# Retimed pooled-projection steps for the first token half in the hand-ordered schedule of a pool-mixer DiT block

A Trainium2 kernel in Tile, reviewed for correctness before it was run.

## The reference

~~~python
import jax, jax.numpy as jnp
from jax import lax
import numpy as np
D_MODEL = 1024
BATCH = 1
SEQ = 1024
DEPTH = 1
CTX_LEN = 256
GRID_W = 64
N_MIXERS = 3
ALPHA = (2 * DEPTH) ** 0.25
BETA = (8 * DEPTH) ** -0.25
LN_EPS = 1e-6
RMS_EPS = 1e-6
N_MOD = 6
FFN_HIDDEN = -(-8 * D_MODEL // (3 * 256)) * 256
POOL_WINDOWS = (2, 4, 8, 16)
N_POOL_GROUPS = len(POOL_WINDOWS)
POOL_GROUP_DIM = D_MODEL // N_POOL_GROUPS
HGRN_HEAD_DIM = 128
HGRN_HEADS = D_MODEL // HGRN_HEAD_DIM
HGRN_CHUNK = 64
NA_HEAD_DIM = 64
NA_HEADS = D_MODEL // NA_HEAD_DIM
NA_ROWS = 8
NA_COLS = 16
NA_QBLOCK = 16
NA_KBAND = 32
N_POOL_LAYERS = len(range(0, DEPTH, N_MIXERS))
N_HGRN_LAYERS = len(range(1, DEPTH, N_MIXERS))
N_NA_LAYERS = len(range(2, DEPTH, N_MIXERS))
kernel_name = 'hybrid_pool_hgrn2_natten_dit_trunk'
def layer_norm(x, g, b):
    xf = x.astype(jnp.float32)
    mu = jnp.mean(xf, axis=-1, keepdims=True)
    var = jnp.mean(jnp.square(xf - mu), axis=-1, keepdims=True)
    return ((xf - mu) * lax.rsqrt(var + LN_EPS) * g + b).astype(x.dtype)
def swiglu(h, w_in, w_out):
    gt, up = jnp.split(h @ w_in, 2, axis=-1)
    return (jax.nn.silu(gt) * up) @ w_out
def centred_window_mean(h, w):
    L = h.shape[1]
    lo = w // 2
    hi = w - 1 - lo
    t = np.arange(L)
    start = np.clip(t - lo, 0, L)
    end = np.clip(t + hi + 1, 0, L)
    hf = h.astype(jnp.float32)
    cs = jnp.concatenate([jnp.zeros_like(hf[:, :1]), jnp.cumsum(hf, axis=1)], axis=1)
    cnt = jnp.asarray((end - start).astype(np.float32))
    return ((cs[:, end] - cs[:, start]) / cnt[None, :, None]).astype(h.dtype)
def multiscale_pool(h, w_group, scale):
    B, L, D = h.shape
    outs = []
    for g, w in enumerate(POOL_WINDOWS):
        hg = h[..., g * POOL_GROUP_DIM:(g + 1) * POOL_GROUP_DIM]
        outs.append(centred_window_mean(hg, w) - hg)
    p = jnp.stack(outs, axis=2)
    y = jnp.einsum('blgc,gcd->blgd', p, w_group).reshape(B, L, D)
    return y * scale
def pool_mixer(hx, hc, w_group, scale, need_ctx):
    ox = multiscale_pool(hx, w_group, scale)
    oc = multiscale_pool(hc, w_group, scale) if need_ctx else None
    return ox, oc
def chunk_gated_scan(q, k, v, log_f, s0):
    B, H, L, DK = q.shape
    DV = v.shape[-1]
    C = HGRN_CHUNK
    n = L // C
    def chunks(a):
        return jnp.moveaxis(a.reshape(B, H, n, C, a.shape[-1]), 2, 0)
    lower = jnp.asarray(np.tril(np.ones((C, C), dtype=bool)))
    def step(s, inp):
        q_c, k_c, v_c, g_c = inp
        b = jnp.cumsum(g_c, axis=2)
        rel = jnp.where(lower[:, :, None], b[:, :, :, None, :] - b[:, :, None, :, :], -jnp.inf)
        a = jnp.einsum('bhtd,bhsd,bhtsd->bhts', q_c, k_c, jnp.exp(rel))
        o = jnp.einsum('bhts,bhse->bhte', a, v_c) + jnp.einsum('bhtd,bhde->bhte', q_c * jnp.exp(b), s)
        b_end = b[:, :, -1:, :]
        s_new = jnp.exp(b_end)[:, :, 0, :, None] * s + jnp.einsum('bhsd,bhse->bhde', k_c * jnp.exp(b_end - b), v_c)
        return s_new, o
    s_fin, o = lax.scan(step, s0, (chunks(q), chunks(k), chunks(v), chunks(log_f)))
    o = jnp.moveaxis(o, 0, 2).reshape(B, H, L, DV)
    return o, s_fin
def hgrn2_mixer(hx, hc, w_in, lb_fwd, lb_bwd, norm_w, w_out, need_ctx):
    def heads(a):
        B_, L_, _ = a.shape
        return a.reshape(B_, L_, HGRN_HEADS, HGRN_HEAD_DIM).transpose(0, 2, 1, 3).astype(jnp.float32)
    def project(h):
        q, v, zf, zb, g = jnp.split(h @ w_in, 5, axis=-1)
        return heads(jax.nn.silu(q)), heads(v), heads(zf), heads(zb), g
    def gate(z, lb):
        lb = lb.reshape(HGRN_HEADS, 1, HGRN_HEAD_DIM)
        f = lb + (1.0 - lb) * jax.nn.sigmoid(z)
        return 1.0 - f, jnp.log(f)
    def flip(a):
        return jnp.flip(a, axis=2)
    qx, vx, zfx, zbx, gx = project(hx)
    qc, vc, zfc, zbc, gc = project(hc)
    s0 = jnp.zeros((hc.shape[0], HGRN_HEADS, HGRN_HEAD_DIM, HGRN_HEAD_DIM), jnp.float32)
    kcf, lcf = gate(zfc, lb_fwd)
    kxf, lxf = gate(zfx, lb_fwd)
    oc_f, sc_f = chunk_gated_scan(qc, kcf, vc, lcf, s0)
    ox_f, _ = chunk_gated_scan(qx, kxf, vx, lxf, sc_f)
    kcb, lcb = gate(zbc, lb_bwd)
    kxb, lxb = gate(zbx, lb_bwd)
    oc_b, sc_b = chunk_gated_scan(flip(qc), flip(kcb), flip(vc), flip(lcb), s0)
    ox_b, _ = chunk_gated_scan(flip(qx), flip(kxb), flip(vx), flip(lxb), sc_b)
    def readout(o, g, dtype):
        B_, H_, L_, E_ = o.shape
        o = o * lax.rsqrt(jnp.mean(o * o, axis=-1, keepdims=True) + RMS_EPS)
        o = o.transpose(0, 2, 1, 3).reshape(B_, L_, H_ * E_).astype(dtype)
        return (o * norm_w * jax.nn.silu(g)) @ w_out
    ox = readout(ox_f + flip(ox_b), gx, hx.dtype)
    oc = readout(oc_f + flip(oc_b), gc, hc.dtype) if need_ctx else None
    return ox, oc
def na_mixer(hx, hc, w_qkv, rpb, w_out, need_ctx):
    B, L, D = hx.shape
    rows = L // GRID_W
    kr = min(NA_ROWS, rows)
    scale = NA_HEAD_DIM ** -0.5
    def qkv(h):
        B_, L_, _ = h.shape
        z = (h @ w_qkv).reshape(B_, L_, 3, NA_HEADS, NA_HEAD_DIM)
        return [jnp.moveaxis(z[:, :, m], 1, 2) for m in range(3)]
    qx, kx, vx = qkv(hx)
    qc, kc, vc = qkv(hc)
    def grid(a):
        return a.reshape(B, NA_HEADS, rows, GRID_W, NA_HEAD_DIM)
    qg, kg, vg = grid(qx), grid(kx), grid(vx)
    n_cb = GRID_W // NA_QBLOCK
    qcol = np.arange(GRID_W).reshape(n_cb, NA_QBLOCK)
    band_start = np.clip(np.arange(n_cb) * NA_QBLOCK - NA_COLS // 2, 0, GRID_W - NA_KBAND)
    kcol = band_start[:, None] + np.arange(NA_KBAND)
    win_start = np.clip(qcol - NA_COLS // 2, 0, GRID_W - NA_COLS)
    col_ok = (kcol[:, None, :] >= win_start[:, :, None]) & (kcol[:, None, :] < win_start[:, :, None] + NA_COLS)
    dcol_idx = np.clip(kcol[:, None, :] - qcol[:, :, None] + NA_COLS - 1, 0, 2 * NA_COLS - 2)
    col_ok = jnp.asarray(col_ok)
    n_loc = kr * NA_KBAND
    def row_block(r):
        rs = jnp.clip(r - kr // 2, 0, rows - kr)
        q_r = lax.dynamic_index_in_dim(qg, r, axis=2, keepdims=False)
        k_r = lax.dynamic_slice_in_dim(kg, rs, kr, axis=2)[:, :, :, kcol]
        v_r = lax.dynamic_slice_in_dim(vg, rs, kr, axis=2)[:, :, :, kcol]
        q_b = q_r.reshape(B, NA_HEADS, n_cb, NA_QBLOCK, NA_HEAD_DIM)
        s_loc = jnp.einsum('bhjqd,bhajkd->bhjqak', q_b, k_r).astype(jnp.float32) * scale
        drow = rs + jnp.arange(kr) - r + NA_ROWS - 1
        bias = rpb[:, drow][:, :, dcol_idx].transpose(0, 2, 3, 1, 4)
        s_loc = jnp.where(col_ok[:, :, None, :], s_loc + bias.astype(jnp.float32), -jnp.inf)
        s_loc = s_loc.reshape(B, NA_HEADS, n_cb, NA_QBLOCK, n_loc)
        s_ctx = jnp.einsum('bhjqd,bhmd->bhjqm', q_b, kc).astype(jnp.float32) * scale
        p = jax.nn.softmax(jnp.concatenate([s_loc, s_ctx], axis=-1), axis=-1).astype(vx.dtype)
        p_loc = p[..., :n_loc].reshape(B, NA_HEADS, n_cb, NA_QBLOCK, kr, NA_KBAND)
        o = jnp.einsum('bhjqak,bhajke->bhjqe', p_loc, v_r) + jnp.einsum('bhjqm,bhme->bhjqe', p[..., n_loc:], vc)
        return o.reshape(B, NA_HEADS, GRID_W, NA_HEAD_DIM)
    o = lax.map(row_block, jnp.arange(rows))
    ox = o.transpose(1, 0, 3, 2, 4).reshape(B, L, D) @ w_out
    oc = None
    if need_ctx:
        s = jnp.einsum('bhqd,bhkd->bhqk', qc, kc).astype(jnp.float32) * scale
        pc = jax.nn.softmax(s, axis=-1).astype(vc.dtype)
        occ = jnp.einsum('bhqk,bhkd->bhqd', pc, vc)
        oc = occ.transpose(0, 2, 1, 3).reshape(hc.shape[0], hc.shape[1], D) @ w_out
    return ox, oc
def setup_inputs(seed: int = 0) -> dict:
    key = jax.random.key(seed)
    ks = jax.random.split(key, 20)
    D = D_MODEL
    F = FFN_HIDDEN
    GD = POOL_GROUP_DIM
    def nrm(k, shape, s):
        return jax.random.normal(k, shape, jnp.float32) * s
    return {
        'x': nrm(ks[0], (BATCH, SEQ, D), 1.0),
        'c': nrm(ks[1], (BATCH, D), 1.0),
        'ctx': nrm(ks[2], (BATCH, CTX_LEN, D), 1.0),
        'c_ctx': nrm(ks[3], (D,), 1.0),
        'mod_w': nrm(ks[4], (DEPTH, D, N_MOD * D), 0.5 * D ** -0.5),
        'mod_b': nrm(ks[5], (DEPTH, N_MOD * D), 0.02),
        'ln_g': 1.0 + nrm(ks[6], (DEPTH, 2, D), 0.02),
        'ln_b': nrm(ks[7], (DEPTH, 2, D), 0.02),
        'ffn_w_in': nrm(ks[8], (DEPTH, D, 2 * F), D ** -0.5),
        'ffn_w_out': nrm(ks[9], (DEPTH, F, D), BETA * F ** -0.5),
        'pool_w': nrm(ks[10], (N_POOL_LAYERS, N_POOL_GROUPS, GD, GD), BETA * GD ** -0.5),
        'pool_scale': 1.0 + nrm(ks[11], (N_POOL_LAYERS, D), 0.02),
        'hgrn_w_in': nrm(ks[12], (N_HGRN_LAYERS, D, 5 * D), D ** -0.5),
        'hgrn_lb_logits': 1.0 + nrm(ks[13], (2, DEPTH, D), 0.02),
        'hgrn_norm_w': 1.0 + nrm(ks[14], (N_HGRN_LAYERS, D), 0.02),
        'hgrn_w_out': nrm(ks[15], (N_HGRN_LAYERS, D, D), BETA * D ** -0.5),
        'na_w_qkv': nrm(ks[16], (N_NA_LAYERS, D, 3 * D), D ** -0.5),
        'na_rpb': nrm(ks[17], (N_NA_LAYERS, NA_HEADS, 2 * NA_ROWS - 1, 2 * NA_COLS - 1), 0.02),
        'na_w_out': nrm(ks[18], (N_NA_LAYERS, D, D), BETA * D ** -0.5),
    }
def reference(x, c, ctx, c_ctx, mod_w, mod_b, ln_g, ln_b, ffn_w_in, ffn_w_out,
              pool_w, pool_scale, hgrn_w_in, hgrn_lb_logits, hgrn_norm_w, hgrn_w_out,
              na_w_qkv, na_rpb, na_w_out):
    p_lb = jax.nn.softmax(hgrn_lb_logits.astype(jnp.float32), axis=1)
    lower_bounds = jnp.cumsum(p_lb, axis=1) - p_lb[:, :1]
    s_c = jax.nn.silu(c)
    s_cc = jax.nn.silu(c_ctx)
    for i in range(DEPTH):
        last = i == DEPTH - 1
        kind = i % N_MIXERS
        j = i // N_MIXERS
        mod_x = s_c @ mod_w[i] + mod_b[i]
        mod_c = s_cc @ mod_w[i] + mod_b[i]
        sh1, sc1, g1, sh2, sc2, g2 = jnp.split(mod_x[:, None, :], N_MOD, axis=-1)
        csh1, csc1, cg1, csh2, csc2, cg2 = jnp.split(mod_c, N_MOD, axis=-1)
        hx = x * (1.0 + sc1) + sh1
        hc = ctx * (1.0 + csc1) + csh1 if (kind != 0 or not last) else None
        if kind == 0:
            ox, oc = pool_mixer(hx, hc, pool_w[j], pool_scale[j], not last)
        elif kind == 1:
            ox, oc = hgrn2_mixer(hx, hc, hgrn_w_in[j], lower_bounds[0, i], lower_bounds[1, i],
                                 hgrn_norm_w[j], hgrn_w_out[j], not last)
        else:
            ox, oc = na_mixer(hx, hc, na_w_qkv[j], na_rpb[j], na_w_out[j], not last)
        x = layer_norm(ALPHA * x + g1 * ox, ln_g[i, 0], ln_b[i, 0])
        x = layer_norm(ALPHA * x + g2 * swiglu(x * (1.0 + sc2) + sh2, ffn_w_in[i], ffn_w_out[i]),
                       ln_g[i, 1], ln_b[i, 1])
        if not last:
            ctx = layer_norm(ALPHA * ctx + cg1 * oc, ln_g[i, 0], ln_b[i, 0])
            ctx = layer_norm(ALPHA * ctx + cg2 * swiglu(ctx * (1.0 + csc2) + csh2, ffn_w_in[i], ffn_w_out[i]),
                             ln_g[i, 1], ln_b[i, 1])
    return x
_drawn_inputs = setup_inputs
def setup_inputs(seed=0):
    import zlib
    import numpy as np
    out = dict(_drawn_inputs(seed))
    spreads = {}
    factors = {'mod_b': 4.471, 'pool_scale': 8.0}
    for name, (base, spread) in spreads.items():
        noise = np.random.default_rng([zlib.crc32(name.encode()), seed]).standard_normal(out[name].shape)
        drawn = base * np.exp(spread * noise) if base else spread * noise
        out[name] = __import__('jax').numpy.asarray(drawn.astype(out[name].dtype))
    for name, factor in factors.items():
        out[name] = (out[name] * factor).astype(out[name].dtype)
    return out
~~~

## The kernel before

This version read memory that it had not written, or went out of bounds:

~~~text
RuntimeError: Attempt to read data for sbuf tensor wpsh0_89 (id: 29) accessed memory that's uninitialized
~~~

~~~python
from contextlib import ExitStack
import numpy as np
import concourse.bass as bass
import concourse.tile as tile
from concourse import mybir
from concourse._compat import with_exitstack
from concourse.masks import make_identity
F32 = mybir.dt.float32
F32R = mybir.dt.float32r
ACT = mybir.ActivationFunctionType
ALU = mybir.AluOpType
P = 128
D = 1024
T = 1024
F = 2816
KT = D // P
TT = T // P
NF = F // P
HALF = 512
ALPHA = 2.0**0.25
LN_EPS = 1e-6
WINDOWS = (2, 4, 8, 16)
REACH = 8
STAGES = 4
BAND = P + 2 * REACH
SH1, SC1, G1, SH2, SC2, G2 = range(6)
ORDER = ((1, 2, 3, 4), (5, 6, 7, 0))
def pool_constants():
    t = np.arange(T)
    mid = np.zeros((P, 4, BAND), np.float32)
    halo = np.zeros((P, 4, 2, 2 * REACH), np.float32)
    sums = np.zeros((P, 2, 4), np.float32)
    edge = np.zeros((P, 4, 2, REACH), np.float32)
    for g, w in enumerate(WINDOWS):
        lo, hi = w // 2, w - 1 - w // 2
        start, end = np.clip(t - lo, 0, T), np.clip(t + hi + 1, 0, T)
        m = np.zeros((T, T), np.float64)
        for i in t:
            m[i, start[i] : end[i]] = 1.0 / (end[i] - start[i])
        m -= np.eye(T)
        m = m.astype(np.float32)
        b = 3 * P
        mid[:, g] = m[b - REACH : b + P + REACH, b : b + P].T
        for half in range(2):
            r = 2 * REACH * half
            halo[r : r + REACH, g, half, :REACH] = m[b : b + REACH, b - REACH : b].T
            halo[r + REACH : r + 2 * REACH, g, half, REACH:] = m[b - REACH : b, b : b + REACH].T
        s = m.astype(np.float64).sum(1)
        sums[:, 0, g], sums[:, 1, g] = s[:P], s[T - P :]
        edge[:, g, 0] = m[T - REACH :, T - P :].T
        edge[:, g, 1] = m[:REACH, :P].T
    return np.concatenate([q.reshape(P, -1) for q in (mid, halo, edge, sums)], 1)
N_MID, N_HALO, N_EDGE, N_SUMS = 4 * BAND, 4 * 4 * REACH, 4 * 2 * REACH, 8
@with_exitstack
def trunk_kernel(ctx: ExitStack, tc: tile.TileContext, x, c, mod_w, mod_b, ln_g, ln_b, ffn_w_in, ffn_w_out,
                 pool_w, pool_scale, consts, out):
    nc = tc.nc
    keep = ctx.enter_context(tc.tile_pool(name="keep", bufs=1))
    ring = ctx.enter_context(tc.tile_pool(name="ring", bufs=1))
    psum = ctx.enter_context(tc.tile_pool(name="psum", bufs=4, space=bass.MemoryType.PSUM))
    dram = ctx.enter_context(tc.tile_pool(name="dram", bufs=1, space=bass.MemoryType.DRAM))
    def slot(tag, name, bufs, dt=F32, shape=(P, 1024)):
        return ring.tile(list(shape), dt, tag=tag, name=name, bufs=bufs)
    def stage(name, shape=(P, 1024)):
        return slot("stg", name, STAGES, F32, shape)
    def row(name, shape=(P, 1024)):
        return slot("row", name, 3, F32, shape)
    def half_row(name):
        return slot("tmp", name, 4, F32, (P, HALF))
    def wh_slot(name, dt=F32R, shape=(P, 4, 256)):
        return slot("wh", name, 6, dt, shape)
    def wl_slot(name, dt=F32R, shape=(P, 4, 256)):
        return slot("wl", name, 6, dt, shape)
    def bank(name, tag="pm"):
        return psum.tile([P, HALF], F32, tag=tag, name=name, bufs=4)
    def small(name, shape, bufs=1, tag=None):
        return keep.tile(list(shape), F32, tag=tag or name, name=name, bufs=bufs)
    def mm3(ps, lh, ll, rh, rl, first, last):
        nc.tensor.matmul(ps, lh, rh, start=first, stop=False)
        nc.tensor.matmul(ps, lh, rl, start=False, stop=False)
        nc.tensor.matmul(ps, ll, rh, start=False, stop=last)
    def split(hi, lo, src):
        nc.scalar.copy(hi, src)
        nc.vector.tensor_tensor(lo, src, hi.bitcast(F32), ALU.subtract)
    plan = []
    def at(when, do, *args):
        plan.append((when, len(plan), do, args))
    def carry_out():
        with tc.manual_schedule():
            for _, _, do, args in sorted(plan, key=lambda p: p[:2]):
                do(*args)
        plan.clear()
    tiles = {}
    staged = []
    def at_staged(until, do, *args):
        free = [t for t, _ in staged[-1:]] + [t for _, t in staged[-STAGES:][:1] if len(staged) >= STAGES]
        when = max(free, default=1.5) + 0.01
        staged.append((when, until))
        at(when, do, *args)
    def load(key, make, src):
        t = tiles[key] = make()
        nc.sync.dma_start(t, src)
    rows = small("rows", (72, P))
    cols = small("cols", (P, 72))
    ident = small("ident", (P, P))
    ones = small("ones", (P, P))
    eps = small("eps", (P, 1))
    s_col = small("s_col", (P, KT))
    s_wide = small("s_wide", (P, P))
    cst = small("consts", (P, N_MID + N_HALO + N_EDGE + N_SUMS))
    mid = cst[:, :N_MID].rearrange("p (g t) -> p g t", g=4)
    halo_band = cst[:32, N_MID : N_MID + N_HALO].rearrange("p (g h t) -> p g h t", g=4, h=2)
    edge = cst[:, N_MID + N_HALO : N_MID + N_HALO + N_EDGE].rearrange("p (g e t) -> p g e t", g=4, e=2)
    row_sum = cst[:, N_MID + N_HALO + N_EDGE :].rearrange("p (e g) -> p e g", e=2)
    def fill_constants():
        make_identity(nc, ident)
        nc.gpsimd.memset(ones, 1.0)
        nc.gpsimd.memset(eps, LN_EPS)
    def end_band():
        for at_, src in ((slice(0, P), mid[:, :, :P]), (slice(P, P + REACH), edge[:, :, 0])):
            nc.gpsimd.tensor_scalar(ends[:, :, at_], src, 1.0, None, ALU.mult)
    def vector_rows(a, b, src):
        nc.sync.dma_start(rows[a:b, :], src.rearrange("(j p) -> j p", p=P))
    def to_columns():
        ps = bank("ps_cols")
        nc.tensor.transpose(ps[:, :72], rows, ident[:72, :72])
        nc.vector.tensor_copy(cols, ps[:, :72])
        nc.scalar.activation(s_col, cols[:, 0:8], ACT.Silu)
        nc.scalar.activation(small("root", (P, 1)), eps, ACT.Sqrt)
        nc.gpsimd.tensor_scalar(s_wide, ones, s_col[:, KT - 1 : KT], None, ALU.mult)
    xr = [slot(f"xr{i}", f"x{i}", 1) for i in range(TT)]
    halo = wl_slot("halo", F32, (32, D))
    ends = row("ends", (P, 4, P + REACH))
    HALO_ROWS = ((P, 5 * P), (5 * P, P))
    def load_x(i):
        nc.sync.dma_start(xr[i], x[i * P : (i + 1) * P, :])
    def load_halo():
        for half, (before, after) in enumerate(HALO_ROWS):
            r = 2 * REACH * half
            nc.sync.dma_start(halo[r : r + REACH, :], x[before - REACH : before, :])
            nc.sync.dma_start(halo[r + REACH : r + 2 * REACH, :], x[after : after + REACH, :])
    at(0, fill_constants)
    at(0.1, nc.sync.dma_start, cst, consts)
    at(0.15, end_band)
    at(0.2, load_x, 1)
    at(0.3, vector_rows, 0, 8, c[0])
    at(0.4, vector_rows, 8, 56, mod_b)
    at(0.5, vector_rows, 56, 64, ln_g[0])
    at(0.6, vector_rows, 64, 72, ln_b[0])
    at(0.7, load_halo)
    for n, i in enumerate((2, 3, 4, 5, 6, 7, 0)):
        at(0.8 + 0.01 * n, load_x, i)
    at(3.6, to_columns)
    def half_pair(half, name, dt=F32R, shape=(P, KT, HALF)):
        return [slot(f"h{q}{half}", f"{name}_{q}{half}", 1, dt, shape) for q in "hl"]
    pt = [half_pair(half, "pt") for half in range(2)]
    def pool_spans(half):
        def inner(s, a, b, skip):
            return (s, a, b, lambda g: mid[:, g, skip : skip + b - a])
        if half == 0:
            return [inner(1, 0, P + REACH, REACH), inner(2, P - REACH, 2 * P + REACH, 0),
                    inner(3, 2 * P - REACH, 3 * P + REACH, 0), inner(4, 3 * P - REACH, HALF, 0)]
        return [inner(5, 0, P + REACH, REACH), inner(6, P - REACH, 2 * P + REACH, 0),
                (7, 2 * P - REACH, 3 * P, lambda g: ends[:, g, :]),
                (0, 3 * P, 3 * P + REACH, lambda g: edge[:, g, 1, :]), inner(0, 3 * P + REACH, HALF, 2 * REACH)]
    pt_bank = {}
    def pool_inner(half, ct, n):
        s, a, b, rhs = pool_spans(half)[n]
        if n == 0:
            pt_bank[half, ct] = bank(f"ps_pt{half}_{ct}", "pm" if ct % 2 else "pj")
        nc.tensor.matmul(pt_bank[half, ct][:, a:b], xr[s][:, ct * P : (ct + 1) * P], rhs(ct // 2),
                         start=n == 0, stop=False, skip_group_check=True)
    def pool_outer(half, ct):
        ps = pt_bank[half, ct].rearrange("p (a b) -> p a b", b=REACH)[:, 0 :: HALF // REACH - 1, :]
        nc.tensor.matmul(ps, halo[:, ct * P : (ct + 1) * P],
                         halo_band[:, ct // 2, half, :].rearrange("p (a b) -> p a b", b=REACH),
                         start=False, stop=True, skip_group_check=True)
    def pool_split(half, ct):
        split(pt[half][0][:, ct, :], pt[half][1][:, ct, :], pt_bank.pop((half, ct)))
    for n in range(4):
        for ct in range(KT):
            at(5 + 2 * n + ct * 0.25, pool_inner, 0, ct, n)
    for ct in range(KT):
        at(13 + ct * 0.25, pool_outer, 0, ct)
        at(13.1 + ct * 0.6, pool_split, 0, ct)
        for n in range(5):
            at(14.5 + ct * 1.3, pool_inner, 1, ct, n)
        at(14.5 + ct * 1.3, pool_outer, 1, ct)
        at(16 + ct * 1.3, pool_split, 1, ct)
    def accumulate(acc, w, k, first):
        if first:
            nc.vector.tensor_scalar(acc, w, s_col[:, k : k + 1], None, ALU.mult)
        else:
            nc.vector.scalar_tensor_tensor(acc, w, s_col[:, k : k + 1], acc, ALU.mult, ALU.add)
    def mod_start(j, seeded):
        acc = tiles["acc", j] = row(f"acc{j}")
        if seeded:
            nc.gpsimd.memset(acc, 0.0)
            nc.sync.dma_start(acc[0:1, :], mod_b[j * D : (j + 1) * D].rearrange("(o d) -> o d", o=1))
    def mod_add(j, k, first):
        accumulate(tiles["acc", j], tiles.pop(("mw", j, k)), k, first)
    def mod_load(j, k):
        load(("mw", j, k), lambda: mod_tile(j, k), mod_w[k * P : (k + 1) * P, j * D : (j + 1) * D])
    def mod_tile(j, k):
        if j == SC1 or j == G1 and k >= STAGES:
            return (wh_slot, wl_slot)[(k + (j == SC1)) % 2](f"mw{j}_{k}", F32, (P, 1024))
        return stage(f"mw{j}_{k}")
    def mod_sum(j, seeded, starts, loads, adds):
        at(starts, mod_start, j, seeded)
        for k in range(KT):
            if loads[k] is None:
                at_staged(adds[k], mod_load, j, k)
            else:
                at(loads[k], mod_load, j, k)
            if k < KT - 1:
                at(adds[k], mod_add, j, k, k == 0 and not seeded)
    def bias_col(j):
        return cols[:, 8 + j * KT : 8 + (j + 1) * KT]
    def mod_col(j, plus, dst):
        acc, last = tiles.pop(("acc", j)), tiles.pop(("mw", j, KT - 1))
        ps = bank(f"ps_col{j}")
        for src, by in ((acc, ones[:, 0:1]), (last, s_col[:, KT - 1 : KT])):
            for n in range(KT):
                nc.tensor.matmul(ps[:, n : n + 1], src[:, n * P : (n + 1) * P], by, start=src is acc and n == 0,
                                 stop=src is last and n == KT - 1, skip_group_check=True)
        nc.vector.scalar_tensor_tensor(dst, ps[:, :KT], plus, bias_col(j), ALU.add, ALU.add)
    def over_partitions(pairs, name):
        banks = [bank(f"ps_{name}_{h}") for h in range(2)]
        for n, (by, src) in enumerate(pairs):
            for h, ps in enumerate(banks):
                nc.tensor.matmul(ps, by, src[:, column_half(h)], start=n == 0, stop=n == len(pairs) - 1)
        return banks
    def mod_row(j):
        return over_partitions([(ones, tiles.pop(("acc", j))), (s_wide, tiles.pop(("mw", j, KT - 1)))], f"row{j}")
    def column_half(h):
        return slice(h * HALF, (h + 1) * HALF)
    def load_pool_w(j, w):
        tiles["wp", j] = w
        nc.sync.dma_start(w, pool_w[2 * j : 2 * j + 2].rearrange("g (k p) d -> p (g k) d", p=P))
    sc1 = small("sc1", (P, KT))
    mod_sum(SC1, False, 1, [1.1] * KT, [19 + 1.45 * k for k in range(KT)])
    at(29, mod_col, SC1, 1.0, sc1)
    at(1.2, lambda: load_pool_w(0, wh_slot("wp0", F32)))
    at(1.2, lambda: load_pool_w(1, wl_slot("wp1", F32)))
    wps = [[slot(f"wp{q}{j}", f"wps{q}{j}", 1, F32R, (P, 4, 256)) for j in range(2)] for q in "hl"]
    def scale_pool_w(n):
        j, k = n // 4, n % 4
        w, hi, s = tiles["wp", j][:, k, :], wps[0][j][:, k, :], sc1[:, n : n + 1]
        nc.scalar.activation(hi, w, ACT.Copy, scale=s)
        nc.vector.scalar_tensor_tensor(wps[1][j][:, k, :], w, s, hi.bitcast(F32), ALU.mult, ALU.subtract)
    for n in range(KT):
        at(31.5 + 0.4 * n, scale_pool_w, n)
    def pooled(half, p, h):
        ps = bank(f"ps_ox{half}_{p}_{h}")
        for g in (2 * h, 2 * h + 1):
            dst = ps[:, (g % 2) * 256 : (g % 2 + 1) * 256]
            for k in range(2):
                lh, ll = (q[:, 2 * g + k, p * P : (p + 1) * P] for q in pt[half])
                rh, rl = (q[h][:, 2 * (g % 2) + k, :] for q in wps)
                mm3(dst, lh, ll, rh, rl, k == 0, k == 1)
        return ps
    def pooled_kept(half, p, h):
        if h == 0:
            tiles["ox", half, p] = (wh_slot, wl_slot)[p % 2](f"ox{half}_{p}", F32, (P, 1024))
        nc.scalar.copy(tiles["ox", half, p][:, column_half(h)], pooled(half, p, h))
    for p in range(4):
        for h in range(2):
            at(32.5 + 2.6 * p + 1.3 * h, pooled_kept, 0, p, h)
    g1 = slot("g1", "g1", 1)
    def make_g1():
        for h, ps in enumerate(mod_row(G1)):
            nc.vector.tensor_tensor(g1[:, column_half(h)], ps, tiles["psc"][:, column_half(h)], ALU.mult)
    mod_sum(G1, True, 1.3, [None] * STAGES + [34 + 1.5 * k for k in range(KT - STAGES)],
            [33.3 + 1.45 * k for k in range(KT)])
    at(40, load, "psc", lambda: row("psc"), pool_scale.partition_broadcast(P))
    at(44, make_g1)
    stats, xn_of = {}, {}
    def weigh(engine, half, p):
        o = tiles["ox", half, p]
        engine.tensor_tensor(o, o, g1, ALU.mult)
    def residual_sum(half, p):
        i = ORDER[half][p]
        mv = stats[i] = small(f"mv{i}", (P, 6), 4, "mv")
        nc.vector.scalar_tensor_tensor(xr[i], xr[i], ALPHA, tiles["ox", half, p], ALU.mult, ALU.add,
                                       accum_out=mv[:, 0:1])
        nc.vector.tensor_scalar(mv[:, 1:2], mv[:, 0:1], -1.0 / D, None, ALU.mult)
    def spread(half, p):
        i = ORDER[half][p]
        mv = stats[i]
        nc.scalar.activation(tiles.pop(("ox", half, p)), xr[i], ACT.Square, bias=mv[:, 1:2], accum_out=mv[:, 2:3])
        nc.scalar.activation(mv[:, 3:4], mv[:, 2:3], ACT.Sqrt, bias=eps[:, 0:1], scale=1.0 / D)
    def norm(half, p):
        i = ORDER[half][p]
        z, mv = xr[i], stats[i]
        nc.vector.reciprocal(mv[:, 4:5], mv[:, 3:4])
        if half:
            nc.vector.tensor_scalar(z, z, mv[:, 1:2], mv[:, 4:5], ALU.add, ALU.mult)
        else:
            nc.vector.tensor_tensor(mv[:, 5:6], mv[:, 1:2], mv[:, 4:5], ALU.mult)
            nc.scalar.activation(z, z, ACT.Identity, bias=mv[:, 5:6], scale=mv[:, 4:5])
    def keep_rows(half):
        for i in ORDER[half]:
            xn_of[i] = dram.tile([P, D], F32, tag=f"xn{i}", name=f"xn{i}", bufs=1)
            nc.sync.dma_start(xn_of[i], xr[i])
    for p, (weighed, summed, squared, normed) in enumerate(((45.5, 46.7, 48, 50.3), (47.9, 49.1, 50.4, 51.6),
                                                           (45.4, 50.5, 51.8, 53), (45.4, 51.7, 53.1, 54.5))):
        at(weighed, weigh, nc.gpsimd if p > 1 else nc.vector, 0, p)
        at(summed, residual_sum, 0, p)
        at(squared, spread, 0, p)
        at(normed, norm, 0, p)
    gain = small("gain", (P, KT))
    shift = small("shift", (P, KT))
    def mod2_add(j, q, k):
        if j == SC2 and k == 0:
            both = half_row(f"acc2_{q}")
            tiles["acc2", SC2, q], tiles["acc2", SH2, q] = both[:, :256], both[:, 256:]
        accumulate(tiles["acc2", j, q], tiles["m2", j, q, k // 4][:, k % 4, :], k, k == 0)
    def mod2_whole(q, n, j):
        if n == 0:
            tiles["ps_m2", q] = bank(f"ps_m2_{q}")
        ps = tiles["ps_m2", q]
        for m in range(2):
            for k in range(KT):
                nc.tensor.matmul(ps[:, 2 * n + m : 2 * n + m + 1],
                                 tiles["m2", j, q, k // 4][:, k % 4, m * P : (m + 1) * P], s_col[:, k : k + 1],
                                 start=k == 0, stop=k == KT - 1)
    def mod2_finish(q):
        ps = tiles.pop(("ps_m2", q), None) or bank(f"ps_m2_{q}")
        for n, j in enumerate((SC2, SH2)):
            for m in range(2):
                if ("acc2", j, q) not in tiles:
                    continue
                nc.tensor.matmul(ps[:, 2 * n + m : 2 * n + m + 1], tiles["acc2", j, q][:, m * P : (m + 1) * P],
                                 ones[:, 0:1], start=True, stop=True)
        k2 = slice(2 * q, 2 * q + 2)
        sc, sh = small(f"sc2_{q}", (P, 2), 2, "sc2"), shift[:, k2]
        nc.vector.scalar_tensor_tensor(sc, ps[:, 0:2], 1.0, bias_col(SC2)[:, k2], ALU.add, ALU.add)
        nc.vector.tensor_tensor(gain[:, k2], sc, cols[:, 56:64][:, k2], ALU.mult)
        nc.vector.tensor_tensor(sh, sc, cols[:, 64:72][:, k2], ALU.mult)
        nc.vector.tensor_tensor(sh, sh, ps[:, 2:4], ALU.add)
        nc.vector.tensor_tensor(sh, sh, bias_col(SH2)[:, k2], ALU.add)
    def mod2(q, adds, on_vector, done):
        for n, j in enumerate((SC2, SH2)):
            col = j * D + q * 256
            for kh in range(2):
                at_staged(adds[n] + 0.4 * (4 * kh + 3), load, ("m2", j, q, kh),
                          lambda j=j, kh=kh: stage(f"m2_{j}_{q}_{kh}", (P, 4, 256)),
                          mod_w[kh * HALF : (kh + 1) * HALF, col : col + 256].rearrange("(k p) n -> p k n", p=P))
            if not on_vector:
                at(adds[n], mod2_whole, q, n, j)
                continue
            for k in range(KT):
                at(adds[n] + 0.4 * k, mod2_add, j, q, k)
        at(done, mod2_finish, q)
    hT = [None, None]
    def start_hidden_in(half):
        hT[half] = half_pair(half, "h")
    def to_hidden_in(half, k):
        ps = bank(f"ps_h{half}_{k}")
        for n, i in enumerate(ORDER[half]):
            nc.tensor.transpose(ps[:, n * P : (n + 1) * P], xr[i][:, k * P : (k + 1) * P], ident)
        h32 = half_row(f"h32_{half}_{k}")
        hi, lo = (q[:, k, :] for q in hT[half])
        nc.scalar.activation(h32, ps, ACT.Identity, bias=shift[:, k : k + 1], scale=gain[:, k : k + 1])
        nc.scalar.copy(hi, h32)
        nc.vector.tensor_tensor(lo, h32, hi.bitcast(F32), ALU.subtract)
    def w_in_load(pair, kh, part):
        col = part * F + pair * 256
        w = tiles["wi", pair, kh, part] = stage(f"wi{pair}_{kh}_{part}", (P, 4, 256))
        nc.sync.dma_start(w, ffn_w_in[kh * HALF : (kh + 1) * HALF, col : col + 256].rearrange(
            "(k p) n -> p k n", p=P))
    def w_in_split(pair, kh, part):
        hi, lo = wh_slot(f"wih{pair}_{kh}_{part}"), wl_slot(f"wil{pair}_{kh}_{part}")
        split(hi, lo, tiles.pop(("wi", pair, kh, part)))
        tiles["w", pair, kh, part] = hi, lo
    def w_in(pair):
        for kh in range(2):
            for part in range(2):
                w_in_load(pair, kh, part)
                w_in_split(pair, kh, part)
    a_of, jobs = {}, {}
    def job_step(pair, half, k):
        if k == 0:
            jobs[pair, half] = {(part, m): bank(f"ps_u{pair}_{half}_{part}_{m}", "pj")
                                for m in range(2) for part in range(2)}
        rh, rl = (q[:, k, :] for q in hT[half])
        for (part, m), ps in jobs[pair, half].items():
            lh, ll = (q[:, k % 4, m * P : (m + 1) * P] for q in tiles["w", pair, k // 4, part])
            mm3(ps, lh, ll, rh, rl, k == 0, k == KT - 1)
    def job_finish(pair, half):
        banks = jobs.pop((pair, half))
        for m in range(2):
            f = 2 * pair + m
            a = half_row(f"a{f}_{half}")
            nc.scalar.activation(a, banks[0, m], ACT.Silu)
            nc.vector.tensor_tensor(a, a, banks[1, m], ALU.mult)
            d = dram.tile([P, HALF], F32, tag=f"a{f}_{half}", name=f"ad{f}_{half}", bufs=1)
            nc.sync.dma_start(d, a)
            a_of[f, half] = d
    def whole_job(pair, half):
        for k in range(KT):
            job_step(pair, half, k)
        job_finish(pair, half)
    def w_in_at(pair, kh, when, step):
        for part in range(2):
            at_staged(when + step * part, w_in_load, pair, kh, part)
            at(when + step * part, w_in_split, pair, kh, part)
    mod2(0, (48, 53), False, 57)
    w_in_at(0, 0, 53.5, 1)
    mod2(1, (55, 58.5), True, 62)
    w_in_at(0, 1, 62.2, 1)
    mod2(2, (64.5, 67.8), True, 71)
    mod2(3, (71, 74.2), True, 77.5)
    w_in_at(1, 0, 79, 1)
    w_in_at(1, 1, 83, 2)
    at(55, start_hidden_in, 0)
    for k, (seen, used) in enumerate(zip((57.2, 57.4, 62.5, 63.5, 71.5, 72.5, 78, 79),
                                         (59, 61.6, 64.3, 66.9, 72.8, 75.5, 79.3, 82))):
        at(seen, to_hidden_in, 0, k)
        at(used, job_step, 0, 0, k)
    at(84, job_finish, 0, 0)
    for k in range(KT):
        at(84.1 + 2.6 * k, job_step, 1, 0, k)
    at(105, job_finish, 1, 0)
    for p, (kept, summed) in enumerate(((69.5, 73), (77.7, 81))):
        for h in range(2):
            at(kept, pooled_kept, 1, p, h)
        at(summed, weigh, nc.vector, 1, p)
        at(summed, residual_sum, 1, p)
        at(summed + 1, spread, 1, p)
        at(summed + 4, norm, 1, p)
    sh1 = small("sh1", (P, KT))
    mod_sum(SH1, False, 62, [None] * KT, [85 + 1.45 * k for k in range(KT)])
    at(96, mod_col, SH1, 0.0, sh1)
    for j in range(2):
        at_staged(97, lambda j=j: load_pool_w(j, stage(f"wpr{j}", (P, 4, 256))))
    def shift_through():
        acc = tiles["acc_v"] = row("acc_v")
        for n in range(KT):
            w, dst, s = tiles["wp", n // 4][:, n % 4, :], acc[:, (n // 2) * 256 : (n // 2 + 1) * 256], sh1[:, n : n + 1]
            if n % 2 == 0:
                nc.vector.tensor_scalar(dst, w, s, None, ALU.mult)
            else:
                nc.vector.scalar_tensor_tensor(dst, w, s, dst, ALU.mult, ALU.add)
    def shift_rows():
        bent = tiles["bent"] = row("bent")
        for h, ps in enumerate(over_partitions([(ones, tiles.pop("acc_v"))], "v")):
            nc.scalar.copy(bent[:, column_half(h)], ps)
    at(97, shift_through)
    at(100, shift_rows)
    def bent_sum(p):
        i = ORDER[1][p]
        o = tiles["ox", 1, p] = row(f"ox1_{p}")
        for h in range(2):
            ps = pooled(1, p, h)
            for g in (2 * h, 2 * h + 1):
                s = slice(g * 256, (g + 1) * 256)
                nc.vector.scalar_tensor_tensor(o[:, s], tiles["bent"][:, s], row_sum[:, 1 if i else 0, g : g + 1],
                                               ps[:, (g % 2) * 256 : (g % 2 + 1) * 256], ALU.mult, ALU.add)
        weigh(nc.vector, 1, p)
        residual_sum(1, p)
    for p in range(2, 4):
        at(101 + 5 * (p - 2), bent_sum, p)
        at(105 + 5 * (p - 2), spread, 1, p)
        at(109 + 5 * (p - 2), norm, 1, p)
    w_in_at(2, 0, 98, 1)
    w_in_at(2, 1, 108, 2)
    for k in range(KT):
        at(105.1 + 2.6 * k, job_step, 2, 0, k)
    at(126.5, job_finish, 2, 0)
    at(115, start_hidden_in, 1)
    for k in range(KT):
        at(116 + 1.3 * k, to_hidden_in, 1, k)
        at(126.6 + 2.6 * k, job_step, 2, 1, k)
    at(148, job_finish, 2, 1)
    for half in range(2):
        at(62 + 60 * half, keep_rows, half)
    carry_out()
    for pair in (1, 0):
        w_in(pair)
        whole_job(pair, 1)
    for pair in range(3, NF // 2):
        if pair == 8:
            mod_start(G2, True)
            for k in range(KT):
                mod_load(G2, k)
                if k < KT - 1:
                    mod_add(G2, k, False)
            g2 = slot("g1", "g2", 1)
            for h, ps in enumerate(mod_row(G2)):
                nc.vector.tensor_copy(g2[:, column_half(h)], ps)
        w_in(pair)
        for half in range(2):
            whole_job(pair, half)
    PLACES = [("xr0", "xr1"), ("xr2", "xr3"), ("xr4", "xr5"), ("xr6", "xr7"), ("wph0", "wpl0"), ("wph1", "wpl1"),
              "h0", "h0", "h0", "h0", "h1", "h1", "h1", "h1",
              ("xr0", "xr1"), ("xr2", "xr3"), ("xr4", "xr5"), ("xr6", "xr7"), ("wph0", "wpl0"), ("wph1", "wpl1"),
              "h0", "h0"]
    RELOADED = ["h1", "h1", "h1", "h1", ("xr0", "xr1"), ("xr2", "xr3"), ("xr4", "xr5"), ("xr6", "xr7"),
                ("wph0", "wpl0"), ("wph1", "wpl1")]
    block = {}
    def w_out(f, place, again=""):
        w = stage(f"wo{f}{again}")
        nc.sync.dma_start(w, ffn_w_out[f * P : (f + 1) * P, :])
        if isinstance(place, str):
            at, tiles = block.get(place, (4, None))
            if at == 4:
                at, tiles = 0, half_pair(int(place[1]), f"wo{f}{again}", F32R, (P, 4, 1024))
            block[place] = (at + 1, tiles)
            hi, lo = (q[:, at, :] for q in tiles)
        else:
            hi, lo = (slot(tag, f"wo{f}{again}_{tag}", 1, F32R) for tag in place)
        split(hi, lo, w)
        return hi, lo
    def hidden(f, half):
        src = half_row(f"ar{f}_{half}")
        nc.sync.dma_start(src, a_of[f, half])
        a = wl_slot(f"as{f}_{half}", F32R, (P, 2, HALF))
        split(a[:, 0, :], a[:, 1, :], src)
        return a
    def out_steps(banks, f_list, a, w, first, last):
        for b, ps in enumerate(banks):
            t, s = slice((b // 2) * P, (b // 2 + 1) * P), column_half(b % 2)
            for f in f_list:
                hi, lo = w[f]
                mm3(ps, a[f][:, 0, t], a[f][:, 1, t], hi[:, s], lo[:, s], first and f == f_list[0],
                    last and f == f_list[-1])
            if last:
                yield b, ps
    def bring_row(name, src):
        r = wh_slot(name, F32, (P, 1024))
        nc.sync.dma_start(r, src.partition_broadcast(P))
        return r
    w_of = {}
    lg1 = lb1 = lg2 = lb2 = None
    def residual(half):
        res = []
        for p, i in enumerate(ORDER[half]):
            z = row(f"res{i}") if p else wh_slot(f"res{i}", F32, (P, 1024))
            nc.sync.dma_start(z, xn_of[i])
            nc.vector.scalar_tensor_tensor(z, z, ALPHA, lg1, ALU.mult, ALU.mult)
            nc.vector.scalar_tensor_tensor(z, lb1, ALPHA, z, ALU.mult, ALU.add)
            res.append(z)
        return res
    for half in range(2):
        order = list(range(NF)) if half == 0 else list(range(10, NF)) + list(range(10))
        head, tail = 2, 5 if half else 4
        cuts = [order[:head]] + [[f] for f in order[head : NF - tail]] + [order[NF - tail :]]
        banks = [bank(f"ps_y{half}_{b}", "pj" if b < 4 else "pm") for b in range(8)]
        a = {}
        res = None
        for n, f_list in enumerate(cuts):
            for f in f_list:
                if half == 0:
                    w_of[f] = w_out(f, PLACES[f])
                elif f < 10:
                    w_of[f] = w_out(f, RELOADED[f], "r")
                a[f] = hidden(f, half)
            if half == 0 and n == 6:
                lg1, lb1 = bring_row("lg1", ln_g[0]), bring_row("lb1", ln_b[0])
                lg2, lb2 = bring_row("lg2", ln_g[1]), bring_row("lb2", ln_b[1])
            if n == len(cuts) - 4:
                res = residual(half)
            for b, ps in out_steps(banks, f_list, a, w_of, n == 0, n == len(cuts) - 1):
                p, h = b // 2, b % 2
                i, z, s = ORDER[half][p], res[p], column_half(h)
                y = half_row(f"y{i}_{h}")
                nc.vector.tensor_tensor(y, ps, g2[:, s], ALU.mult)
                nc.vector.tensor_tensor(z[:, s], z[:, s], y, ALU.add)
                if h == 0:
                    st = small(f"su{i}", (P, 2, 6), 3, "st")
                nc.vector.bn_stats(st[:, h, :], z[:, s])
                if h == 1:
                    mv = small(f"mw{i}", (P, 4), 3, "mv2")
                    nc.vector.bn_aggr(mv[:, 0:2], st)
                    nc.scalar.activation(mv[:, 2:3], mv[:, 1:2], ACT.Sqrt, bias=eps[:, 0:1])
                    nc.vector.reciprocal(mv[:, 3:4], mv[:, 2:3])
                    mu, rstd = mv[:, 0:1], mv[:, 3:4]
                    for s in (column_half(0), column_half(1)):
                        nc.vector.scalar_tensor_tensor(z[:, s], z[:, s], mu, lg2[:, s], ALU.subtract, ALU.mult)
                        nc.vector.scalar_tensor_tensor(z[:, s], z[:, s], rstd, lb2[:, s], ALU.mult, ALU.add)
                        nc.sync.dma_start(out[i * P : (i + 1) * P, s], z[:, s])
def kernel(**inputs):
    import concourse.bacc as bacc
    from concourse.bass_utils import run_bass_kernel_spmd
    nc = bacc.Bacc("TRN2", target_bir_lowering=False, num_devices=1)
    a = {k: np.ascontiguousarray(inputs[k]) for k in
         ("x", "c", "mod_w", "mod_b", "ln_g", "ln_b", "ffn_w_in", "ffn_w_out", "pool_w", "pool_scale")}
    for k in ("x", "mod_w", "mod_b", "ln_g", "ln_b", "ffn_w_in", "ffn_w_out", "pool_w", "pool_scale"):
        a[k] = a[k][0]
    a["consts"] = pool_constants()
    aps = {k: nc.dram_tensor(f"in_{k}", v.shape, mybir.dt.from_np(v.dtype), kind="ExternalInput").ap()
           for k, v in a.items()}
    out = nc.dram_tensor("out_0", (T, D), F32, kind="ExternalOutput").ap()
    with tile.TileContext(nc) as tc:
        trunk_kernel(tc, *aps.values(), out)
    r = run_bass_kernel_spmd(nc, [{f"in_{k}": v for k, v in a.items()}], core_ids=[0])
    return r.results[0]["out_0"].reshape(1, T, D)
~~~

## The change

The kernel orders its first phase by hand: each step is registered with a time, and `carry_out` emits the steps sorted by that time. This change moves the pooled projections of the first four token tiles to `33 + 2.6 * p + 1.4 * h`. Each projection then follows the scaling of the pool-weight slices it multiplies by, while still interleaving with the gate-row sums and the weight streaming.

~~~diff
--- before.py
+++ after.py
@@ -264,9 +264,9 @@
             tiles["ox", half, p] = (wh_slot, wl_slot)[p % 2](f"ox{half}_{p}", F32, (P, 1024))
         nc.scalar.copy(tiles["ox", half, p][:, column_half(h)], pooled(half, p, h))
     for p in range(4):
         for h in range(2):
-            at(32.5 + 2.6 * p + 1.3 * h, pooled_kept, 0, p, h)
+            at(33 + 2.6 * p + 1.4 * h, pooled_kept, 0, p, h)
     g1 = slot("g1", "g1", 1)
     def make_g1():
         for h, ps in enumerate(mod_row(G1)):
             nc.vector.tensor_tensor(g1[:, column_half(h)], ps, tiles["psc"][:, column_half(h)], ALU.mult)
~~~

## The check

The check is the build for the chip, then a run in the instruction-level simulator with its race detector on. The run must end, and the outputs must be finite and agree with the reference within bounds. The ways it can end:

A. it passes
B. a data race: two accesses to the same memory (SBUF, PSUM or DRAM) that nothing orders, a PSUM bank conflict among them
C. a semaphore race: a wait that different increments can meet, or an increment or clear that is not ordered with a wait and can change what the wait sees
D. deadlock or hang: instructions wait on each other for ever, whether the build finds the cycle, the simulator stops, or the run times out
E. NaN or inf turns up in an output or on the way
F. wrong values: finite, but they differ from the reference by more than the check allows
G. a read of memory that was never written or still holds another tile's data, or an access out of bounds
H. the build refuses the kernel: no space, an operand or instruction that the hardware rules do not allow, or a check of the builder such as low-precision accumulation
I. the chip stops the program with an error

## The review, before the run

The earlier failure was a matmul reading `wpsh0` before all of it was written. `carry_out` sorts on `(when, index)`, so emission order decides which reads come after which writes. I re-derived those orders.

**The changed place.** `scale_pool_w(n)` runs at `31.5 + 0.4 * n`: 31.5, 31.9, 32.3, 32.7 fill `wps[*][0]`, and 33.1, 33.5, 33.9, 34.3 fill `wps[*][1]`. `pooled(half, p, h)` reads all four slices of `wps[*][h]`.
- Old times: h=0 at 32.5 came before n=3 at 32.7, which is the reported read. h=1 at 33.8 came before n=6 and n=7, a second instance.
- New times: h=0 at 33.0 is after 32.7, and h=1 at 34.4 is after 34.3. Both halves are covered, the second by 0.1, far above float error.
- Later tiles run at 35.6 to 42.2. `pt[0]` is complete at 17.3.

**Consumers of the moved work.** `make_g1` is at 44. `weigh` starts at 45.4, after the last `pooled_kept` at 42.2. `hh0`/`hl0` are rewritten by `to_hidden_in` from 57.2, after that last read of `pt[0]`.

**Slots near the change.**
- `wh` order is unchanged: `ox0_0` 33, `mw2_4` 34, `mw2_6` 37, `ox0_2` 38.2. Earlier tenants end by 32.7.
- In `wl`, `mw2_5` (35.5) now precedes `ox0_1` (35.6). All six earlier tenants end by 34.3, so the swap is harmless.
- The `ox0_*` tiles end at `spread`, by 53.1; the first `w_in_split` is at 53.5.
- Each pooled step takes one `pm` bank and drains it at once.

**PSUM flags.** `pooled` opens two groups in one bank, the second after the first has finished. The PSUM page says a first matmul clears the bank's bits, not its data, so the first 256 columns survive. `mod_col` starts only at n=0, and later columns overwrite on clear bits. The pool spans cover 0 to 512 in both halves, so `pool_split` reads no unwritten column.

**Later reads, not reached by the failed run.**
- G1: loads 34, 35.5, 37 precede adds 39.1, 40.55, 42.0. The k=7 load at 38.5 precedes 44.
- `gain`/`shift`: `mod2_finish` at 57, 62, 71, 77.5 precedes each `to_hidden_in` (57.2, 62.5, 71.5, 78).
- `job_step`: pair 0 second-half weights are split at 62.2 and 63.2, used at 72.8. Pair 1: 83 and 85 against 94.5. Pair 2: 108 and 110 against 115.5.
- Half 1: norms end at 114, transposes start at 116, and `keep_rows(1)` is at 122.
- `mv` has four slots; half 0 releases all by 54.5, and half 1 starts at 73.

**Least trusted place.** `at_staged` records mw0_7 as free at 95.15, but `mod_col(SH1)` reads it at 96. At 95.16 `w_in_load(2, 0, 1)` wants a fifth `stg` slot while mw0_7, wpr0, wpr1 and wi2_0_0 are live. The sync queue waits for matmuls that need only loads issued by 89.36 and adds ending at 93.7, so no cycle exists. This is untouched, and the previous version got through the build with it.

**After the plan.** `PLACES` reuses xr, wp and h slots only after their readers. `RELOADED` brings back f=0..9 after f=10..19 are consumed. The tail holds five `wl` tiles of six. The four broadcast rows plus one residual take five `wh` slots of six. DRAM spills go through tracked tiles.

**Numerics.** Scaling pool weights by `1 + sc1` after pooling is exact algebra. Each pooling row sums to about zero, so omitting the shift on interior tiles is negligible. The three-product split keeps nearly fp32 accuracy. The folded first norm and the final norm match the reference.

Chances: A 87%, B 2%, C 1%, D 2%, E 1%, F 3%, G 3%, H 1%, I 0%.

Forecast: A

## The result

The version passed the check.

## Why

**The repaired order.** The failing run names `wpsh0`, the high half of `wps[*][0]`. `carry_out` emits steps sorted by `(when, index)`, so a read emitted before a write has no producer to wait for; Tile can only order the write after it.

- Scaling runs at `31.5 + 0.4 * n`. Slices 0 to 3 of `wps[*][0]` are written at 31.5, 31.9, 32.3 and 32.7. Slices 0 to 3 of `wps[*][1]` are written at 33.1, 33.5, 33.9 and 34.3.
- `pooled` reads all four slices of `q[h]`, because `2 * (g % 2) + k` takes 0 to 3.
- The old first reader stood at 32.5, before 32.7. The new one stands at 33.0.
- The old second reader stood at 33.8, before 33.9 and 34.3. The new one stands at 34.4.

The earlier run stopped at the first of these reads, so the second was never reached. That it was broken too follows from the code and was not run. Shifting only the base to 33 and keeping 1.3 would put the second reader at a nominal 34.3, level with the last scaling. The order would then hang on float rounding and the registration index. That variant was not run.

**Slots disturbed by the move.** `ox0_1` moves from 35.1 to 35.6 and falls behind `mw2_5` at 35.5 in the `wl` ring. Its six slots first hold the halo, four SC1 tiles and `wp1`, and the last reader among these is the scaling at 34.3. Either order therefore finds free slots. In `wh` the order stays `ox0_0`, `mw2_4`, `mw2_6`, `ox0_2`. The last moved step is at 42.2, still before `make_g1` at 44 and the first `weigh` at 45.4.

**PSUM.** In `pool_inner` only `n == 0` carries `start`. The Trainium skill, "PSUM — Partial Sum Buffer", says that such a matmul clears the written-bits of the whole bank in the quadrants it writes. Columns first reached by a later span are then overwritten, and overlapping columns accumulate. The spans cover 0 to 512, and `pool_outer` adds into columns 0–7 and 504–511, already written by then. Setting `start` on every span would discard the sums in the overlaps. In `pooled` the second group in the bank starts after the first has ended, and clearing bits leaves the first group's data in place.

**Staging ring.** `wi2_0_1` is requested at 95.16, while `mw0_7` is read by `mod_col` at 96. The sync queue waits there for the tensor engine. Those matmuls need only loads issued at 89.36 or earlier and adds ending at 93.7, so the wait ends. The pass confirms that no cycle forms.

**What stays open.** The pooling matrix is a mean minus identity, so every row sums to zero up to rounding, at the sequence ends as well. The SH1 path (`shift_through`, `shift_rows`, `row_sum`) therefore contributes almost nothing. A finite error there of ordinary size would hardly show in the values, so the pass says little about its arithmetic. The pass also does not show how much room the output had within its bounds.

## On a chip

No chip run is shown. The overlapping pooling spans rely on the written-bit rules that the Trainium skill, "PSUM — Partial Sum Buffer", reports as measured on trn2, which supports them there. Nothing shown settles how the chip rounds the `F32R` high and low parts, or whether its activation tables move the values closer to the bounds.

## The review in hindsight

The forecast was right. The deciding step was to list all eight scaling times against both readers: "h=0 at 33.0 is after 32.7, and h=1 at 34.4 is after 34.3." It did not stop at the buffer in the error message. It found that the old second reader was broken as well and checked that the change covered it.

It then looked for what the move itself disturbed, and found the one reordering in the `wl` ring: "`mw2_5` (35.5) now precedes `ox0_1` (35.6)". It closed that with the last use of the earlier tenants. The staging wait at 95.16 was named as the least trusted place and closed by tracing what the matmuls at 96 need.

One support there has a limit: "the previous version got through the build with it" speaks against a deadlock over slots, which the build finds, but it shows nothing of the simulated run at that point, since the earlier run had stopped at a much earlier step. The dependency trace beside it covers that part.

The numerics line speaks of "omitting the shift on interior tiles". The row sums vanish at the end tiles too, so the whole shift path is nearly without effect on the output.

## What to carry to other kernels

In a schedule ordered by hand, list the time of every write to a buffer and compare the latest one with the earliest read of each part. A run that stops at its first unwritten read says nothing about later readers, so check the sibling readers of the same pattern too. After moving steps, list the tenants of each shared slot ring in the new order and confirm that earlier tenants have finished. A passing value check does not vouch for a term that is zero by construction.
